# A change to a kernel

A Trainium2 kernel in raw Bass. Each change is traced through the code before it is run; then its result is given, and at the end why.

## The inputs

From the reference program:

~~~python
D_MODEL = 1024
BATCH = 1
SEQ = 512
DEPTH = 2
GRID_W = 64
CTX_LEN = 256
HEAD_DIM = 64
ATTN_DIM = D_MODEL // 2
N_Q_HEADS = ATTN_DIM // HEAD_DIM
N_KV_HEADS = N_Q_HEADS // 4
Q_PER_KV = N_Q_HEADS // N_KV_HEADS
KV_DIM = N_KV_HEADS * HEAD_DIM
GMLP_DIM = D_MODEL - ATTN_DIM
GMLP_GROUP_DIM = 128
N_GMLP_GROUPS = GMLP_DIM // GMLP_GROUP_DIM
CHUNK = 128
MIX_DIM = ATTN_DIM + GMLP_DIM
IN_DIM = ATTN_DIM + 2 * KV_DIM + 2 * GMLP_DIM
FF_DIM = 4 * D_MODEL
Q_BLOCK = 128
ROPE_THETA = 10000.0
EPS = 1e-6
N_MOD = 6
D_MIX = 1024
MLA_HEADS = 6
MLA_Q_RANK = 256
MLA_KV_RANK = 128
MLA_NOPE = 64
MLA_ROPE = 32
MLA_V = 64
POOL_WINDOWS = (2, 4, 8, 16)
POOL_GROUP = 64
POOL_WIDTH = POOL_GROUP * len(POOL_WINDOWS)
FOX_HEADS = 6
FOX_HEAD_DIM = 64
FOX_GATE_BIAS_INIT = 2.0
BLOCK_Q = 128
D_FF = 2816
IN_Q_A = MLA_Q_RANK
IN_KV_A = MLA_KV_RANK
IN_K_ROPE = MLA_ROPE
IN_POOL = POOL_WIDTH
IN_FOX_QKV = 3 * FOX_HEADS * FOX_HEAD_DIM
IN_FOX_F = FOX_HEADS
_drawn_inputs = setup_inputs
def setup_inputs(seed=0):
    out = dict(first_inputs(seed))
    for name, value in second_inputs(seed + 1).items():
        if name != "x":
            out[name + "_2"] = value
    return out
def setup_inputs(seed=0):
    import zlib
    import numpy as np
    out = dict(_drawn_inputs(seed))
    spreads = {}
    factors = {'ctx': 3.222,
     'norm1_g': 4.04,
     'q_norm_g': 8.0,
     'k_norm_g': 8.0,
     'gmlp_norm_g': 6.942,
     'b_spatial': 7.113,
     'norm2_g': 2.79,
     'ffn1_norm_2': 8.0,
     'mix_norm_2': 7.382,
     'q_a_norm_2': 8.0,
     'kv_a_norm_2': 21.626,
     'pool_scale_2': 8.0,
     'ffn2_norm_2': 8.0,
     'final_norm_2': 7.877}
    for name, (base, spread) in spreads.items():
        noise = np.random.default_rng([zlib.crc32(name.encode()), seed]).standard_normal(out[name].shape)
        drawn = base * np.exp(spread * noise) if base else spread * noise
        out[name] = __import__('jax').numpy.asarray(drawn.astype(out[name].dtype))
    for name, factor in factors.items():
        out[name] = (out[name] * factor).astype(out[name].dtype)
    return out
~~~

## The kernel

This version passes the check below. Parts that the changes do not touch are left out, as marked.

~~~python
import math
import numpy as np
import concourse.bass as bass
from concourse import mybir
F32 = mybir.dt.float32
F32R = mybir.dt.float32r
ALU = mybir.AluOpType
ACT = mybir.ActivationFunctionType
AX = mybir.AxisListType
P = 128
D = 1024
KD = D // P
T = 512
C = 256
TT = T // P
CT = C // P
EPS = 1e-6
L = 2
HD = 64
# ... lines 20 to 30 left out
BANK = 512
NEG = -1e38
K_IDENT, K_AVG_D, K_AVG256, K_AVG128, K_AVG64, K_ROT64, K_ROTM, K_MASK = [i * P for i in range(8)]
# ... lines 34 to 71 left out
        for half in range(2):
# ... lines 73 to 79 left out
def build_program(nc, a, out):
    from contextlib import ExitStack
    ctx = ExitStack()
    with ctx:
        slab = ctx.enter_context(nc.sbuf_tensor("slab", [P, 53120], F32))
        at = [nc.sbuf_base - 53120 * 4]
# ... lines 86 to 125 left out
        konst = place("konst", [P, 8 * P])
        rope = place("rope", [P, 2, T])
# ... lines 128 to 151 left out
        ps = ctx.enter_context(nc.psum_tensor("ps", [P, 8 * BANK], F32))
        ident = konst[:, K_IDENT:K_IDENT + P]
        def bank(b, n=BANK):
            return ps[:, b * BANK:b * BANK + n]
        def zt(i, s="lat"):
            if s == "lat":
                return z[:, i * T:(i + 1) * T]
            return z[:, 14 * T + i * C:14 * T + (i + 1) * C]
# ... lines 160 to 164 left out
        W = {"lat": T, "ctx": C}
# ... lines 166 to 177 left out
        S = {n: ctx.enter_context(nc.semaphore(n)) for n in names + dma_names}
# ... lines 179 to 197 left out
            def at(self, name, k):
                return self.base[name] + k
# ... lines 200 to 211 left out
        for l in range(L):
            both = ("lat", "ctx")
            more = both if l < L - 1 else ("lat",)
# ... lines 215 to 248 left out
        lat = ("lat",)
        for l in range(L):
            def half(s, m):
# ... lines 252 to 315 left out
        for st in stages:
# ... lines 317 to 361 left out
        rope_tmp = zt(5)
        def squares(t, s):
            if t in (2, 3):
                return zt(8 + t, s)
            if s == "lat":
                return scr[:, 9472:9984] if t == 1 else scr[:, 8960:9472]
            return scr[:, 256:512] if t == 1 else scr[:, 0:256]
# ... lines 369 to 372 left out
        def q_sums(b, sets, i0, i1):
            nt = TT + CT * ("ctx" in sets)
            return bank(b)[:, 0:8 * nt].rearrange("p (t h) -> p t h", h=8)[:, :, 2 * i0:2 * i1]
        def q_scales(sets, i0, i1):
            nt = TT + CT * ("ctx" in sets)
            return rq[:, 0:nt, 2 * i0:2 * i1]
        def q_scale(st, u):
            hd, qt = unit(st, u)
# ... lines 381 to 443 left out
        def unit(st, u):
            pair, r = divmod(u, 2 * st.nq)
            return 2 * pair + r % 2, r // 2
# ... lines 447 to 450 left out
        def all_groups(st):
            found = []
            for u in range(st.heads * st.nq):
                for kts in key_groups(st, unit(st, u)[1]):
# ... lines 455 to 458 left out
        def copies(st, i, act):
            return sum(on_act(st, j) == act for j in range(i))
# ... lines 461 to 467 stand in the diff
        def prepares(st, u):
            pair, r = divmod(u, 2 * st.nq)
# ... lines 470 to 478 left out
        def q_rows(s, hd):
            r = 64 * (hd % 2)
            q = q_hl[hd % 4]
            return zt(hd // 2, s)[r:r + 64, :], q[r:r + 64, 0:W[s]], q[64 - r:128 - r, 0:W[s]]
# ... lines 483 to 500 left out
        def k_part(s):
            return k_all[:, C:C + T] if s == "lat" else k_all[:, 0:C]
# ... lines 503 to 515 left out
        with nc.Block() as block:
            @block.sync
            def _(sp):
                def load_chunk(st, c, slot, kt, src):
# ... lines 520 to 523 left out
                    dst = w_raw[:, slot, 0:kt * P].rearrange("p (k m) -> p k m", m=P)[:, :, off:off + width]
                    sp.dma_start(dst, src).then_inc(w_loaded[slot], 16)
# ... lines 526 to 551 left out
                for st in stages:
                    if st.kind == "setup":
                        sp.dma_start(konst[:], a["consts"][:, 0:8 * P]).then_inc(S["konst_loaded"], 16)
# ... lines 555 to 587 left out
                    elif st.kind == "linear_z2":
# ... lines 589 to 592 left out
                        for c in range(16):
# ... lines 594 to 617 left out
                            else:
                                t = Z2_TILES[c]
                                c0 = 128 * t if t < 3 else 416 + 128 * (t - 3)
# ... lines 621 to 641 left out
                    elif st.kind == "finish":
# ... lines 643 to 647 left out
                        sp.wait_ge(S["stored"], 16 * TT)
            @block.tensor
            def _(pe):
# ... lines 651 to 678 left out
                def run_linear(st, free, banks, xs, splits=None, inputs=None, sums=False):
# ... lines 680 to 687 left out
                    def first_pair(sets):
                        total = kt_of(st) * (len(sets) if inputs == "h_lo" else 1)
                        together = inputs == "h_lo" and not sums
                        if together:
# ... lines 692 to 694 left out
                            pair_done = product_pair([bank(banks["lat"] + s, W["lat"]) for s in range(2)], kt_of(st), *xs["lat"],
                                                     W["lat"], lambda k: pe.wait_ge(S["h_lo"], st.at("h_lo", k + 1 - total)))
# ... lines 697 to 741 left out
                def sums_of(st, banks, name):
                    if feeds(st):
                        pe.wait_ge(S[name], st.at(name, 7))
                        for n, b in zip(feed_ends[id(st)], banks):
                            if turned_sums(n):
# ... lines 747 to 752 stand in the diff
                        for t in rows:
                            mm = nc.tensor.transpose(bank(y_bank(t, m // 4))[:, (m % 4) * P:(m % 4 + 1) * P],
                                                     y_tile(m)[:, t * P:(t + 1) * P], ident)
                    return mm
                h = {s: (HH[s], HL[s]) for s in W}
# ... lines 758 to 761 left out
                for st in stages:
                    if st.kind == "setup":
# ... lines 764 to 767 left out
                        def turn_x(i0, i1):
                            for i in range(i0, i1):
# ... lines 770 to 776 left out
                        pe.wait_ge(S["x_loaded"], 16 * TT)
# ... lines 778 to 831 left out
                    elif st.kind == "linear_z":
                        def free(c, s):
                            pe.wait_ge(S["z_taken"], c + (st.at("z_taken", 0) + s - 1))
                        def chunk(c, name):
# ... lines 836 to 839 left out
                            return products(bank(up_banks[name] + c % 2, W[name]), c % 2, KD, hi, lo, W[name],
                                            before if c == 0 else None)
                        def g_turn(j):
                            for i, s, t in g_tiles(j, st.more):
                                mm = nc.tensor.transpose(g_bank(i, s)[:, t * P:(t + 1) * P], zt(10 + i, s)[:, t * P:(t + 1) * P], ident)
                            mm.then_inc(S["g_turned"], 1)
                        def g_mix(j):
                            pe.wait_ge(S["g_hat"], st.at("g_hat", j + 1))
                            for i, s, t in g_tiles(j, st.more):
# ... lines 849 to 865 stand in the diff
                        product_pair([bank(c, T) for c in range(2)], KD, hh_lat, hl_lat, T,
                                     lambda k: pe.wait_ge(S["h_lo"], st.at("h_lo", k + 1 - 2 * KD)))
                        for c, name in [(0, "ctx"), (1, "ctx")] + [(c, s) for c in range(2, 14) for s in st.more]:
# ... lines 869 to 872 left out
                            if name != (st.sets if c < 2 else st.more)[-1]:
                                continue
                            mm.then_inc(S["chunk_done"], 1)
                            if c == 2:
                                pe.wait_ge(S["z_taken"], st.at("z_taken", 2))
                                for s, b in (("lat", 2), ("ctx", 3)):
                                    mm = nc.tensor.matmul(bank(b, W[s]), konst[:, K_AVG64:K_AVG64 + P], squares(4, s),
                                                          start=True, stop=True)
                                mm.then_inc(S["k_ms"], 1)
                                for s, b in (("lat", 6), ("ctx", 7)):
                                    for t in range(W[s] // P):
# ... lines 884 to 902 left out
                            if c == 7 and feeds(st):
                                pe.wait_ge(S["q_fin"], st.at("q_fin", 1))
# ... lines 905 to 913 left out
                            if c in (11, 12, 13):
# ... lines 915 to 918 left out
                                pe.wait_ge(S["z_taken"], st.at("z_taken", c))
                                pe.wait_ge(S["q_fin"], st.at("q_fin", c - 10))
# ... lines 921 to 933 stand in the diff
                            pe.wait_ge(S["h_lo"], st.at("h_lo", k + 1 - KD))
                        def mla_query(hd):
# ... lines 936 to 945 left out
                        def fox_values(j):
                            pe.wait_ge(S["z_taken"], st.at("z_taken", 7 + j))
# ... lines 948 to 958 left out
                        for c in range(st.chunks):
                            pe.wait_ge(S["w_lo"], st.chunk0 + c + 1)
                            pe.wait_ge(S["z_taken"], st.at("z_taken", c - 1))
# ... lines 962 to 1021 left out
                    elif st.kind == "linear_r":
                        def taken(c, s):
                            pe.wait_ge(S["r_taken"], c + (st.at("r_taken", 0) + s - 1))
                        if st.group is None:
# ... lines 1026 to 1030 left out
                            for c in range(2):
                                pe.wait_ge(S["w_lo"], st.chunk0 + c + 1)
                                taken(0, c)
                                for k in order:
                                    if c == 0 and k in ao:
                                        pe.wait_ge(S["ao_lo"], st.at("ao_lo", ao.index(k) + 1 - len(ao)))
                                    dst = bank(down_banks["lat"] + c)
# ... lines 1038 to 1046 left out
                        elif tail(st):
                            run_linear(st, taken, down_banks, mid2, inputs="mid_lo", splits=[(0, 2, st.sets)])
                            for c in (2, 4, 6):
                                run_linear(st, taken, down_banks, mid2, splits=[(c, c + 2, st.sets)])
                                if c == 4:
                                    turn_y(st, range(4), range(TT))
# ... lines 1053 to 1058 left out
                            turn_y(st, (7,), (0, 1, 2)).then_inc(S["y_turned"], 1)
                        else:
                            run_linear(st, taken, down_banks, mid1 if st.src == "w_ff2" else mid2, inputs="mid_lo")
# ... lines 1062 to 1068 stand in the diff
                            pe.wait_ge(S["r_const"], 4)
                            pe.wait_ge(S["z_taken"], st.at("z_taken", -1))
                            pe.wait_ge(S["mla_qf"], st.at("mla_qf", 0))
# ... lines 1072 to 1078 left out
                        def scores(u):
                            hd, qt = unit(st, u)
                            n = n_keys(st, qt)
                            if st.at("p_exp", u + 1 - s_depth(st)) > 0:
# ... lines 1083 to 1089 stand in the diff
                                if qt == 0:
                                    pe.wait_ge(S["q_los"], st.at("q_los", hd - 1))
                                    pe.wait_ge(S["k_los"], st.qk.at("k_los", 2 + 2 * (hd // 4)))
                                q = q_hl[hd % 4][:, qt * P:(qt + 1) * P]
                                for c0 in range(0, n, BANK):
                                    c1 = min(n, c0 + BANK)
                                    nc.tensor.matmul(dst[:, c0:c1], q, k_hi[:, hd // 4, c0:c1], start=True, stop=False)
                                    mm = nc.tensor.matmul(dst[:, c0:c1], q, k_lo[hd // 4][:, c0:c1], start=False, stop=True)
                            else:
                                if qt == 0:
# ... lines 1100 to 1114 left out
                        def turn_p(v):
                            pe.wait_ge(S["p_norm"], st.at("p_norm", v + 1))
                            p = att_p(st, v, n_keys(st, unit(st, v)[1]))
# ... lines 1118 to 1128 left out
                        def values(v):
                            hd, qt = unit(st, v)
                            pair = hd // 2
                            done = sum(w <= v for w, _ in groups)
                            for act in (True, False):
# ... lines 1134 to 1142 stand in the diff
                            for kt in range(nk):
                                for r in range(2):
# ... lines 1145 to 1148 left out
                                    else:
                                        c0 = kt * P + 64 * r
                                        val = zt(11 + (hd - MLA_H) // 2)[:, c0:c0 + 64]
                                    mm = nc.tensor.matmul(pair_bank(st, pair)[64 * r:64 * r + 64, qt * P:(qt + 1) * P], val,
                                                          att_pt(st, v - 1 + r, kt * P, (kt + 1) * P), start=(kt == 0),
                                                          stop=(kt == nk - 1))
                            mm.then_inc(S["pv_done"], 1)
# ... lines 1156 to 1161 stand in the diff
                                values(u - lag(st) - 2)
                    elif st.kind == "finish":
                        pe.wait_ge(S["sumsq"], st.at("sumsq", 0))
                        for t in range(TT):
                            mm = nc.tensor.matmul(bank(y_bank(3, 1))[:, Y_SUMS + t:Y_SUMS + t + 1], sq_sum2[:, t * P:(t + 1) * P],
                                                  konst[:, K_AVG_D:K_AVG_D + 1], start=True, stop=True)
# ... lines 1168 to 1171 left out
            def _(act):
                def split(g, slot, kt, width=None):
# ... lines 1174 to 1178 left out
                    turn = turns(g, slot)
                    act.wait_ge(w_loaded[slot], turn)
# ... lines 1181 to 1184 left out
                def root(dst, src):
                    return nc.scalar.activation(dst, src, ACT.Sqrt, bias=eps_col[:, 0:1])
                def deferred_root(st):
                    use_table(ACT.Sqrt)
                    act.wait_ge(S["sum_ready"], st.at("sum_ready", 1))
                    root(rstd2, bank(4)).then_inc(S["root_ready"], 1)
# ... lines 1191 to 1198 left out
                def prepare(qk, s, hd):
                    if s == "lat":
                        act.wait_ge(S["q_fin"], qk.at("q_fin", 2 + hd // 2))
                    else:
                        act.wait_ge(S["z_taken"], qk.at("z_taken", 11 + hd // 2))
# ... lines 1204 to 1215 left out
                for st in stages:
                    if st.kind == "setup":
# ... lines 1218 to 1241 left out
                        def take_x(i0, i1):
                            for i in range(i0, i1):
                                act.wait_ge(S["x_turned"], i + 1)
                                t, k0 = i // 2, 4 * (i % 2)
                                dst = x_lat[:, k0:k0 + 4, t * P:(t + 1) * P] if t < TT else \
# ... lines 1247 to 1259 left out
                        hi_copy(mask_r[:], konst[:, K_MASK:K_MASK + P]).then_inc(S["r_const"], 1)
# ... lines 1261 to 1266 left out
                        act.wait_ge(S["x_copied"], 2 * TT)
                        square_x("lat", 0)
                        take_x(2 * TT, 2 * (TT + CT))
                        act.wait_ge(S["x_copied"], 2 * (TT + CT))
                        square_x("ctx", KD)
                    elif st.kind == "norm":
                        use_table(ACT.Sqrt)
                        act.wait_ge(S["sum_ready"], st.at("sum_ready", 1))
                        if st.compact:
                            n = sum(W[s] // P for s in st.sets)
                            root(rs_cols(st.sets), bank(0)[:, 0:n]).then_inc(S["root_ready"], 1)
# ... lines 1278 to 1288 left out
                    elif st.kind == "linear_z2":
                        deferred_root(st)
                        mx = st.mixer
                        for c in range(st.chunks):
# ... lines 1293 to 1296 left out
                            if 1 <= c <= 3:
                                act.wait_ge(S["z_taken"], st.at("z_taken", c))
                                nc.scalar.activation(mla_sq[c - 1], zt(Z2_TILES[c - 1]), ACT.Square).then_inc(S["mla_sq"], 1)
                            if c == 3:
                                act.wait_ge(S["mla_ms"], mx.at("mla_ms", 1))
                                root(mla_rs[1], bank(5)).then_inc(S["mla_root"], 1)
                            if c == 5:
                                act.wait_ge(S["mla_ms"], mx.at("mla_ms", 2))
                                root(mla_rs[0], bank(4)).then_inc(S["mla_root"], 1)
# ... lines 1306 to 1340 left out
                    elif st.kind == "linear_z":
# ... lines 1342 to 1352 left out
                        for c in range(st.chunks):
                            split(st.chunk0 + c + 2, c % 2, KD if c < 12 else next_kt(st))
                            if c == 3:
                                act.wait_ge(S["k_ms"], st.at("k_ms", 1))
                                root(k_rs["lat"], bank(2))
                                root(k_rs["ctx"], bank(3, C)).then_inc(S["k_root"], 1)
# ... lines 1359 to 1373 left out
                            if t <= 4:
# ... lines 1375 to 1378 left out
                                for name in sets:
                                    o = nc.scalar.activation(squares(t, name), bank(up_banks[name] + c % 2, W[name]), ACT.Square)
                            o.then_inc(S["z_taken"], 1)
# ... lines 1382 to 1387 left out
                            if c in (8, 9):
                                kv = c - 8
                                act.wait_ge(S["q_fin"], st.at("q_fin", 1))
# ... lines 1391 to 1404 stand in the diff
                                split(c + (st.chunk0 + 2 + s), s, nkt)
                                if st.prep:
# ... lines 1407 to 1428 left out
                    elif st.kind == "linear_sqrelu":
                        def pair(c, nkt):
                            for s in range(2):
# ... lines 1432 to 1439 left out
                                for name in st.sets:
                                    dst = m1h_lat if name == "lat" else m1h_ctx
# ... lines 1442 to 1500 left out
                    elif st.kind == "finish":
                        use_table(ACT.Sqrt)
                        act.wait_ge(S["sum_ready"], st.at("sum_ready", 1))
                        root(rs_col[:, 0:TT], bank(y_bank(3, 1))[:, Y_SUMS:Y_SUMS + TT]).then_inc(S["root_ready"], 1)
# ... lines 1505 to 1510 left out
            def _(dve):
                chain = [0]
                def link(ins):
                    chain[0] += 1
                    ins.then_inc(S["dve_chain"], 1)
                    dve.wait_ge(S["dve_chain"], chain[0])
# ... lines 1517 to 1523 left out
                def deferred_rstd(st):
                    dve.wait_ge(S["root_ready"], st.at("root_ready", 1))
                    nc.vector.reciprocal(rstd2, rstd2).then_inc(S["rstd_ready"], 1)
# ... lines 1527 to 1556 left out
                def add_biases():
                    while due:
# ... lines 1559 to 1569 left out
                        nc.vector.tensor_tensor(
                            mod_cols(l, blk)[:, :, 0:conds], sums[:, :, 0:conds],
                            bmod[:, 48 * l + 4 * blk:48 * l + 4 * blk + 4].unsqueeze(2).to_broadcast([P, 4, conds]), ALU.add
                            ).then_inc(S["madd"], 1)
                        if (l, blk) in ((0, 9), (1, 3), (1, 9)):
                            dve.wait_ge(S["madd"], n + 2)
                            link(gain(l, 0 if blk == 3 else 1, conds))
                def low(dst, src, hi):
                    return nc.vector.tensor_tensor(dst, src, hi.bitcast(F32), ALU.subtract)
# ... lines 1579 to 1582 left out
                def prepare2(st, n, hd):
                    for j, (x, hi, lo) in enumerate(split2_of(hd)):
                        dve.wait_ge(S["q_his"], n + j)
                        low(lo, x, hi).then_inc(S["q_los"], 1)
                    if MLA_H <= hd < MLA_H + 4:
                        o = bias_rows(hd)[0]
# ... lines 1589 to 1598 stand in the diff
                    if st.kind == "setup":
                        nc.vector.memset(eps_col[:], EPS)
# ... lines 1601 to 1606 left out
                        for i in range(2):
                            nc.vector.tensor_tensor(sel_b[64 * i:64 * i + 64, 0:FOX_H],
                                                    konst[64 * i:64 * i + 64, K_IDENT + 64 * i:K_IDENT + 64 * i + FOX_H],
                                                    konst[64 * i:64 * i + 64, K_IDENT + 64 * i + 32:K_IDENT + 64 * i + 32 + FOX_H],
                                                    ALU.add).then_inc(S["r_const"], 1)
                        dve.wait_ge(S["rows_copied"], 2)
                        link(nc.vector.tensor_scalar(pc[:, R_QK:R_QK + 2], pc[:, R_QK:R_QK + 2], HD ** -0.5, None, ALU.mult))
# ... lines 1614 to 1617 left out
                        def sum_squares(s, n0):
                            for m in range(KD):
                                dve.wait_ge(S["x_sq"], n0 + m + 1)
                                if m == 0:
                                    nc.vector.tensor_copy(sq_sum[s], x_square(n0)[:, 0:W[s]]).then_inc(S["x_sum"], 1)
# ... lines 1623 to 1633 left out
                    elif st.kind == "norm":
                        add_biases()
                        def rstd(s):
# ... lines 1637 to 1639 left out
                            nc.vector.reciprocal(rs, rs).then_inc(S["rstd_ready"], 1)
# ... lines 1641 to 1653 left out
                        if st.compact:
                            dve.wait_ge(S["root_ready"], st.at("root_ready", 1))
                            nc.vector.reciprocal(rs_cols(st.sets), rs_cols(st.sets)).then_inc(S["rs_col"], 1)
                            dve.wait_ge(S["rs_col"], st.at("rs_col", 1))
                            for i, (s, t) in enumerate([(s, t) for s in st.sets for t in range(W[s] // P)]):
                                nc.vector.tensor_scalar(rs_diag[s][:, t * P:(t + 1) * P], ident, rs_col[:, i:i + 1], float(D),
                                                        ALU.mult, ALU.mult).then_inc(S["rs_diag"], 1)
# ... lines 1661 to 1667 left out
                        for i, (m, s) in enumerate(items):
                            if i == KD and not st.compact:
                                rstd("ctx")
                            if st.to_h:
# ... lines 1672 to 1675 left out
                                nc.vector.scalar_tensor_tensor(norm_tmp[i % 2][:, 0:W[s]], X[s][:, m, :], st.a_col(s, m),
                                                               rs_home(st, s), ALU.mult, ALU.mult).then_inc(S["norm_t"], 1)
# ... lines 1678 to 1681 left out
                    elif st.kind == "linear_z":
# ... lines 1683 to 1695 left out
                        def g_rstd(j):
                            n = len(g_tiles(j, st.more))
                            dve.wait_ge(S["g_root"], st.at("g_root", j + 1))
                            link(nc.vector.reciprocal(grs[:, 0:n, :], grs[:, 0:n, :]))
                            nc.vector.scalar_tensor_tensor(gmu[:, 0:n, :], mv[:, 0:n, 0:1], -1.0, grs[:, 0:n, :], ALU.mult, ALU.mult
                                                           ).then_inc(S["g_rs"], 1)
                        def gated(j):
                            dve.wait_ge(S["g_mixed"], st.at("g_mixed", j + 1))
                            dve.wait_ge(S["z_taken"], st.at("z_taken", 8 + 2 * j))
                            for g in (2 * j, 2 * j + 1):
                                for s in st.more:
                                    nt = W[s] // P
                                    o = nc.vector.scalar_tensor_tensor(
# ... lines 1709 to 1711 left out
                                        ws_bias[:, g:g + 1, :].to_broadcast([P, nt, P]), ALU.mult, ALU.add)
                                link(o)
# ... lines 1714 to 1726 stand in the diff
                                add_biases()
                        half = len(g_tiles(0, st.more)) // 2
                        for c in range(st.chunks):
                            add_pieces(st, c)
                            split(st.chunk0 + c + 2, c % 2, KD if c < 12 else next_kt(st))
                            if c == 4:
                                dve.wait_ge(S["k_root"], st.at("k_root", 1))
                                nc.vector.reciprocal(k_rs["lat"], k_rs["lat"])
                                nc.vector.reciprocal(k_rs["ctx"], k_rs["ctx"]).then_inc(S["k_rs"], 1)
                                dve.wait_ge(S["k_rs"], st.at("k_rs", 1))
                                gk = pc[:, R_QK + 2 + st.l:R_QK + 3 + st.l]
                                nc.vector.scalar_tensor_tensor(zt(4), zt(4), gk, k_rs["lat"], ALU.mult, ALU.mult
                                                               ).then_inc(S["k_n"], 1)
                                nc.vector.scalar_tensor_tensor(k_part("ctx"), zt(4, "ctx"), gk, k_rs["ctx"], ALU.mult, ALU.mult
                                                               ).then_inc(S["k_n"], 1)
                                modulation_done(0, 7)
                            if c == 5:
                                dve.wait_ge(S["rope_loaded"], 16)
                                dve.wait_ge(S["g_turned"], st.at("g_turned", 1))
# ... lines 1746 to 1752 stand in the diff
                            if c == 8:
                                dve.wait_ge(S["ws_loaded"], st.at("ws_loaded", 80))
                                gated(0)
                            if c == 9:
                                modulation_done(2, 7)
                                dve.wait_ge(S["g_turned"], st.at("g_turned", 2))
                                g_stats(1, 0, half)
                                lower_k(st, 0)
                            if c == 10:
# ... lines 1762 to 1781 stand in the diff
                        mx = st.mixer
                        u2 = z[:, 3 * T:5 * T].rearrange("p (j t) -> p j t", j=2)
                        ft = zt(15)[0:FOX_H, :]
                        def normed(k, r, rs):
                            nc.vector.scalar_tensor_tensor(zt(k), zt(k), pc[:, r:r + 1], rs, ALU.mult, ALU.mult
                                                           ).then_inc(S["mla_n"], 1)
                        def rope_query(hd):
# ... lines 1789 to 1794 left out
                            link(nc.vector.scalar_tensor_tensor(mla_tb[64:96, :], b[96:128, :], Q_SCALE2, rope[96:128, 1, :],
                                                                ALU.mult, ALU.mult))
                            x = mla_qt[hd][64:96, :]
                            link(nc.vector.scalar_tensor_tensor(x, b[64:96, :], Q_SCALE2, rope[64:96, 0, :], ALU.mult, ALU.mult))
                            nc.vector.tensor_tensor(x, x, mla_tb[64:96, :], ALU.add).then_inc(S["mla_qf"], 1)
# ... lines 1800 to 1804 left out
                        for c in range(st.chunks):
                            if c < 14:
                                split(st.chunk0 + c + 2, c % 2, KD, z2_width(st, c + 2))
                            if c < len(Z2_TILES):
                                dve.wait_ge(S["chunk_done"], st.chunk0 + c + 1)
                                t = Z2_TILES[c]
                                if 5 <= t < 8:
                                    nc.vector.scalar_tensor_tensor(zt(t), bank(c % 2), HD ** -0.5, rstd2, ALU.mult, ALU.mult
                                                                   ).then_inc(S["z_taken"], 1)
                                else:
                                    nc.vector.tensor_tensor(zt(t), bank(c % 2), rstd2, ALU.mult).then_inc(S["z_taken"], 1)
                            else:
                                nc.vector.memset(marks[:, 0:1], 0.0).then_inc(S["z_taken"], 1)
                            if c == 3:
                                dve.wait_ge(S["z_taken"], st.at("z_taken", 4))
# ... lines 1820 to 1829 left out
                            if c == 5:
# ... lines 1831 to 1834 left out
                                nc.vector.tensor_tensor(x, x, mla_tb[64:96, :], ALU.add).then_inc(S["mla_kr"], 1)
# ... lines 1836 to 1868 left out
                    elif st.kind == "linear_r":
                        add_biases()
                        def pair(c, nkt):
                            for s in range(2):
# ... lines 1873 to 1893 left out
                                if st.prep:
# ... lines 1895 to 1897 left out
                                    nc.vector.tensor_scalar(prep_tmp[s], tile_of(x_lat, c + s), pc[:, bass.ds(c + (r + s), 1)],
                                                            None, ALU.mult).then_inc(S["norm_t"], 1)
# ... lines 1900 to 1931 left out
                    elif st.kind == "linear_glu":
                        if st.group == 0:
                            deferred_rstd(st)
                        def pair(i, nkt):
# ... lines 1936 to 1939 left out
                            nc.vector.tensor_tensor(glu_gate, bank(0), rstd2, ALU.mult).then_inc(S["gate_taken"], 1)
                            split(g0 + 3, 1, nkt)
                            dve.wait_ge(S["chunk_done"], g0 + 2)
                            nc.vector.tensor_tensor(glu_up, bank(1), rstd2, ALU.mult).then_inc(S["up_taken"], 1)
# ... lines 1944 to 1946 left out
                            nc.vector.tensor_tensor(glu_t, glu_up, glu_silu, ALU.mult).then_inc(S["t_ready"], 1)
# ... lines 1948 to 1952 left out
                    elif st.kind == "attention":
# ... lines 1954 to 1960 left out
                        for u in range(U + lag(st) + 3):
                            if u < U:
                                n = n_keys(st, unit(st, u)[1])
                                i = u % (lag(st) + 1)
                                dve.wait_ge(S["s_ready"], st.at("s_ready", u + 1))
# ... lines 1966 to 1972 stand in the diff
                            if 1 <= u <= U:
                                v = u - 1
                                i = v % (lag(st) + 1)
                                dve.wait_ge(S["p_exp"], st.at("p_exp", u))
                                nc.vector.reciprocal(rinv[:, i:i + 1], rsum[:, i:i + 1]).then_inc(S["p_inv"], 1)
# ... lines 1978 to 1991 left out
                            if u < U and prepares(st, u):
# ... lines 1993 to 1995 left out
                                else:
                                    n_prep += 2
# ... lines 1998 to 2005 stand in the diff
                        lower_out(st.heads // 2 - 1)
                    elif st.kind == "finish":
                        dve.wait_ge(S["root_ready"], st.at("root_ready", 1))
                        nc.vector.reciprocal(rs_col[:, 0:TT], rs_col[:, 0:TT]).then_inc(S["rs_col"], 1)
                        dve.wait_ge(S["rs_col"], st.at("rs_col", 1))
                        for t in range(TT):
                            dve.wait_ge(S["y_turned"], st.at("y_turned", int(t == TT - 1)))
                            nc.vector.tensor_scalar(z[:, 4096 + t * D + 512:4096 + (t + 1) * D], bank(y_bank(t, 1)), rs_col[:, t:t + 1],
                                                    None, ALU.mult).then_inc(S["y_scaled"], 1)
            @block.gpsimd
            def _(pool):
                chain = [0]
                def link(ins):
                    chain[0] += 1
                    ins.then_inc(S["pool_chain"], 1)
                    pool.wait_ge(S["pool_chain"], chain[0])
# ... lines 2022 to 2031 left out
                nc.gpsimd.memset(marks[:, 3:4], 0.0).then_inc(S["z_taken"], 2)
# ... lines 2033 to 2036 left out
                for st in stages:
# ... lines 2038 to 2048 left out
                    elif st.kind == "attention":
                        for v in range(st.heads * st.nq):
# ... lines 2051 to 2054 left out
                            nc.gpsimd.tensor_scalar(pr, pr, rinv[:, i:i + 1], 0.0, ALU.mult, ALU.add).then_inc(S["p_norm"], 1)
# ... lines 2056 to 2066 left out
                    elif st.kind == "linear_z2":
# ... lines 2068 to 2073 left out
                        pool.wait_ge(S["z_taken"], st.at("z_taken", 6))
# ... lines 2075 to 2102 left out
~~~

## The check

Each version is built for the chip and then run in the instruction-level simulator with its race detector on. The run must end, and the outputs must be finite and agree with the reference within bounds. A version can fail by a data race, a semaphore race, a deadlock, NaN or inf, wrong values, a read of memory that it has not written, or a refusal by the build. The simulator fills memory that was never written with NaN and refuses most reads of bytes that still belong to an earlier tile. The race detector takes semaphore waits and drains, with what follows from them, as order. Queue order serves between TensorE's matmuls and transposes, except in the row-tile case below; on another engine it does not order a compute instruction's write after an earlier compute instruction's read, whatever the distance. It also counts as data races, when nothing orders them, two engines on one PSUM bank and 32-partition quadrant, reads included; two matmuls from different row tiles of one tiling mode into one bank and quadrant; and two Pool instructions in which different Q7 cores both read or both write the same 16 partitions, the cores being counted from each operand's start partition. A wait on an engine's compute instruction covers its earlier compute instructions. Most reads of SBUF or PSUM bytes last written under another tensor's name are refused, padding included.

## Change 1, to the kernel above

~~~diff
--- before.py
+++ after.py
@@ -461,7 +461,7 @@
         def lag(st):
             return 3 if st.first else 4
         def s_slot(st, u, n):
-            b = 2 * (u % 2) if st.first else u % 4
+            b = 2 * ((u + 1) % 2) if st.first else u % 4
             return ps[:, b * BANK:b * BANK + n]
         def s_depth(st):
             return 2 if st.first else 4
@@ -747,6 +747,17 @@
                                 turn_sums(st, n, name)
                             else:
                                 column_sums(n, b)
+                def rotate(i):
+                    nc.tensor.matmul(bank(7), konst[:, K_ROT64:K_ROT64 + P], zt(i), start=True, stop=True
+                                     ).then_inc(S["q_rot"], 1)
+                def q_squares(qk, b, i0, i1):
+                    for s in qk.more:
+                        for t in range(W[s] // P):
+                            for i in range(i0, i1):
+                                c0 = 8 * (t + TT * (s == "ctx")) + 2 * i
+                                mm = nc.tensor.matmul(bank(b)[:, c0:c0 + 2], squares(i, s)[:, t * P:(t + 1) * P],
+                                                      konst[:, K_AVG64:K_AVG64 + P:HD], start=True, stop=True)
+                    mm.then_inc(S["q_ms"], 1)
                 def turn_y(st, tiles, rows):
                     for m in tiles:
                         pe.wait_ge(S["y_ready"], st.at("y_ready", m + 1))
@@ -849,17 +860,6 @@
                                 mm = nc.tensor.matmul(g_bank(i, s)[:, t * P:(t + 1) * P], zt(10 + i, s)[:, t * P:(t + 1) * P],
                                                       ws_t[:, i, :], start=True, stop=True)
                             mm.then_inc(S["g_mixed"], 1)
-                        def rotate(i):
-                            nc.tensor.matmul(bank(7), konst[:, K_ROT64:K_ROT64 + P], zt(i), start=True, stop=True
-                                             ).then_inc(S["q_rot"], 1)
-                        def q_squares(b, i0, i1):
-                            for s in st.more:
-                                for t in range(W[s] // P):
-                                    for i in range(i0, i1):
-                                        c0 = 8 * (t + TT * (s == "ctx")) + 2 * i
-                                        mm = nc.tensor.matmul(bank(b)[:, c0:c0 + 2], squares(i, s)[:, t * P:(t + 1) * P],
-                                                              konst[:, K_AVG64:K_AVG64 + P:HD], start=True, stop=True)
-                            mm.then_inc(S["q_ms"], 1)
                         for c in range(2):
                             pe.wait_ge(S["w_lo"], st.chunk0 + c + 1)
                             free(c, 0)
@@ -921,13 +921,9 @@
                                 rotate(c - 11)
                             if c == 13:
                                 pe.wait_ge(S["gm_t"], st.at("gm_t", 4))
-                                q_squares(2, 0, 3)
+                                q_squares(st, 6, 0, 3)
                         if feeds(st):
                             column_sums(3, 3)
-                        pe.wait_ge(S["z_taken"], st.at("z_taken", 14))
-                        pe.wait_ge(S["q_fin"], st.at("q_fin", 4))
-                        rotate(3)
-                        q_squares(6, 3, 4)
                     elif st.kind == "linear_z2":
                         mx = st.mixer
                         def h_ready(k):
@@ -1062,7 +1058,7 @@
                         sums_of(st, (2, 6), "r_taken")
                     elif st.kind == "attention":
                         if st.first:
-                            pe.wait_ge(S["z_taken"], st.at("z_taken", 0))
+                            pe.wait_ge(S["z_taken"], st.at("z_taken", -1))
                             pe.wait_ge(S["gm_t"], st.at("gm_t", 0))
                             pe.wait_ge(S["v_copied"], st.at("v_copied", 0))
                         else:
@@ -1083,7 +1079,8 @@
                                 pe.wait_ge(S["p_exp"], st.at("p_exp", u + 1 - s_depth(st)))
                             dst = s_slot(st, u, n)
                             if st.first and u == 1:
-                                pe.wait_ge(S["q_root"], st.at("q_root", -1))
+                                if n > BANK:
+                                    pe.wait_ge(S["z_taken"], st.qk.at("z_taken", 14))
                                 if st.l == 0:
                                     pe.wait_ge(S["madd"], 5)
                             if st.first:
@@ -1134,9 +1131,10 @@
                                 n = "pt_act" if act else "pt_dve"
                                 if copies(st, done, act):
                                     pe.wait_ge(S[n], st.at(n, copies(st, done, act)))
-                            if st.first and pair == 0 and qt == 0:
-                                pe.wait_ge(S["q_fin"], st.at("q_fin", 0))
-                                pe.wait_ge(S["q_root"], st.at("q_root", 0))
+                            if st.first and pair < 2 and qt == 0:
+                                pe.wait_ge(S["q_root"], st.qk.at("q_root", 2))
+                                if pair == 1:
+                                    pe.wait_ge(S["q_fin"], st.qk.at("q_fin", 5))
                             if qt == 0 and st.at("ao_lo", pair - 1) > 0:
                                 pe.wait_ge(S["ao_lo"], st.at("ao_lo", pair - 1))
                             nk = n_keys(st, qt) // P
@@ -1156,6 +1154,13 @@
                         for u in range(U + lag(st) + 2):
                             if u < U:
                                 scores(u)
+                            if st.first and st.last_keys and u == 1:
+                                pe.wait_ge(S["z_taken"], st.qk.at("z_taken", 14))
+                                pe.wait_ge(S["q_root"], st.qk.at("q_root", 1))
+                                q_squares(st.qk, 6, 3, 4)
+                            if st.first and st.last_keys and u == 3:
+                                pe.wait_ge(S["q_fin"], st.qk.at("q_fin", 4))
+                                rotate(3)
                             if 0 <= u - lag(st) < U:
                                 turn_p(u - lag(st))
                             if u - lag(st) - 2 >= 0 and (u - lag(st)) % 2:
@@ -1391,14 +1396,14 @@
                                 for half in range(2):
                                     hi_copy(k_hi[64 * half:64 * half + 64, kv, :], k_all[64 * kv:64 * kv + 64, :]
                                             ).then_inc(S["k_his"], 1)
-                            if c == 13:
+                            if c == 12:
                                 if feeds(st):
                                     act.wait_ge(S["fd_free"], 16)
                                 for hd in range(2):
                                     prepare(st, "ctx" if "ctx" in st.more else "lat", hd)
-                        for i0, i1, b in ((0, 3, 2), (3, 4, 6)):
+                        for i0, i1 in ((0, 3), (3, 4)):
                             act.wait_ge(S["q_ms"], st.at("q_ms", 1 + i0 // 3))
-                            root(q_scales(st.more, i0, i1), q_sums(b, st.more, i0, i1)).then_inc(S["q_root"], 1)
+                            root(q_scales(st.more, i0, i1), q_sums(6, st.more, i0, i1)).then_inc(S["q_root"], 1)
                     elif st.kind == "linear_r":
                         def pair(c, nkt):
                             for s in range(2):
@@ -1589,10 +1594,21 @@
                         dve.wait_ge(S["o_zero"], st.at("o_zero", hd - MLA_H + 1))
                         low(split2(hd)[2][o + 32:o + 32 + FOX_H], zt(15)[0:FOX_H, :], fox_cr[0:FOX_H, :]
                             ).then_inc(S["c_lo"], 1)
-                def lower_k(qk, kv):
+                def turn(qk, i, n, dst):
+                    dve.wait_ge(S["q_rot"], qk.at("q_rot", n + 1))
+                    if n:
+                        dve.wait_ge(S["q_fin"], qk.at("q_fin", n))
+                    link(nc.vector.tensor_tensor(rope_tmp, bank(7), rope[:, 1, :], ALU.mult))
+                    link(nc.vector.tensor_tensor(zt(i), zt(i), rope[:, 0, :], ALU.mult))
+                    nc.vector.tensor_tensor(dst, zt(i), rope_tmp, ALU.add).then_inc(S["q_fin"], 1)
+                def q_reciprocals(qk, i0, i1):
+                    dve.wait_ge(S["q_root"], qk.at("q_root", 1 + i0 // 3))
+                    x = q_scales(qk.more, i0, i1)
+                    nc.vector.reciprocal(x, x).then_inc(S["q_rs"], 1)
+                def lower_k(qk, kv, halves=(0, 1)):
                     own = slice(64 * kv, 64 * kv + 64)
                     dve.wait_ge(S["k_his"], qk.at("k_his", 2 * kv + 2))
-                    for half in range(2):
+                    for half in halves:
                         low(k_lo[kv][64 * half:64 * half + 64, :], k_all[own, :], k_hi[own, kv, :]
                             ).then_inc(S["k_los"], 1)
                 for st in stages:
@@ -1714,13 +1730,6 @@
                                 for s in st.more:
                                     o = nc.vector.tensor_tensor(zt(6 + g, s), zt(10 + g, s), zt(6 + g, s), ALU.mult)
                                 o.then_inc(S["gm_t"], 1)
-                        def turn(i, n, dst, st=st):
-                            dve.wait_ge(S["q_rot"], st.at("q_rot", n + 1))
-                            if n:
-                                dve.wait_ge(S["q_fin"], st.at("q_fin", n))
-                            link(nc.vector.tensor_tensor(rope_tmp, bank(7), rope[:, 1, :], ALU.mult))
-                            link(nc.vector.tensor_tensor(zt(i), zt(i), rope[:, 0, :], ALU.mult))
-                            nc.vector.tensor_tensor(dst, zt(i), rope_tmp, ALU.add).then_inc(S["q_fin"], 1)
                         def modulation_done(n, b):
                             if feeds(st):
                                 due.append((feed_ends[id(st)][n], b))
@@ -1746,7 +1755,7 @@
                                 g_stats(0, 0, half)
                             if c == 6:
                                 g_stats(0, half, 2 * half)
-                                turn(4, 0, k_part("lat"))
+                                turn(st, 4, 0, k_part("lat"))
                             if c == 7:
                                 g_rstd(0)
                                 modulation_done(1, 7)
@@ -1762,20 +1771,14 @@
                                 g_stats(1, half, 2 * half)
                             if c == 11:
                                 g_rstd(1)
-                                turn(0, 1, zt(0))
+                                turn(st, 0, 1, zt(0))
                             if c == 12:
                                 gated(1)
-                                turn(1, 2, zt(1))
+                                turn(st, 1, 2, zt(1))
                             if c == 13:
-                                turn(2, 3, zt(2))
                                 for hd in range(2):
                                     prepare(st.at("q_his", hd + 1), "ctx" if "ctx" in st.more else "lat", hd)
-                        for i0, i1 in ((0, 3), (3, 4)):
-                            dve.wait_ge(S["q_root"], st.at("q_root", 1 + i0 // 3))
-                            x = q_scales(st.more, i0, i1)
-                            nc.vector.reciprocal(x, x).then_inc(S["q_rs"], 1)
-                            if i0 == 0:
-                                turn(3, 4, zt(3))
+                        q_reciprocals(st, 0, 3)
                         modulation_done(3, 3)
                     elif st.kind == "linear_z2":
                         deferred_rstd(st)
@@ -1966,7 +1969,9 @@
                                 o = nc.vector.tensor_reduce(nmax[:, i:i + 1], s_slot(st, u, n), AX.X, ALU.max, negate=True)
                                 if st.first:
                                     if u == 0:
-                                        dve.wait_ge(S["q_rs"], st.at("q_rs", 0))
+                                        dve.wait_ge(S["q_rs"], st.qk.at("q_rs", 1))
+                                    if unit(st, u)[0] == 6 and unit(st, u)[1] == 0:
+                                        dve.wait_ge(S["q_rs"], st.qk.at("q_rs", 2))
                                     link(o)
                                     o = nc.vector.tensor_tensor(nmax[:, i:i + 1], nmax[:, i:i + 1], q_scale(st, u), ALU.mult)
                                 o.then_inc(S["s_max"], 1)
@@ -1998,8 +2003,15 @@
                                     prepare2(st, st.at("q_his", n_prep - 1), prepares(st, u))
                             if not st.first and u in (3, 4):
                                 split(st.chunk0 + u - 3, u - 3, KD)
-                            if st.first and st.last_keys and u == 2:
-                                lower_k(st.qk, 1)
+                            if st.first and st.last_keys:
+                                if u == 1:
+                                    turn(st.qk, 2, 3, zt(2))
+                                if u == 2:
+                                    q_reciprocals(st.qk, 3, 4)
+                                if u == 3:
+                                    turn(st.qk, 3, 4, zt(3))
+                                if u in (4, 5):
+                                    lower_k(st.qk, 1, (u - 4,))
                             v = u - lag(st) - 3
                             if 0 <= v < U - 1 and pair_ends(st, v):
                                 lower_out(v // (2 * st.nq))
~~~

### Trace

1. Hunks in order.
- `s_slot`: in first-block attention, even units move to PSUM banks 2,3 and odd units to 0,1.
- `rotate` and `q_squares` are hoisted, and `q_squares` takes `qk`.
- linear_z on TensorE: the first `q_squares` goes to bank 6 instead of 2. The tail (`z_taken` 14, `q_fin` 4, `rotate(3)`, second squares) is removed.
- Attention on TensorE: the start wait drops to `z_taken` -1. At u==1 the `q_root` -1 wait is replaced by `z_taken` 14 if n > 512. The `values` waits change. The second squares go after scores(1) and `rotate(3)` after scores(3).
- ScalarE: `prepare` moves from c==13 to c==12, and both roots read bank 6.
- VectorE: `turn` and `q_reciprocals` are hoisted. `turn` of tiles 2 and 3 and the second reciprocal move to attention u=1, 3, 2. `lower_k(…,1)` is split over u=4,5, and `q_rs` waits are added.

2. Which attention stage comes first after linear_z? `prepare(st, "ctx" if "ctx" in st.more else "lat", hd)` indicates ctx in layer 0 and lat in layer 1. The constructor of `last_keys` is left out. TensorE needs `k_los` 4 for head 4 in whichever stage runs first, and the old `lower_k(st.qk, 1)` sat under `st.first and st.last_keys`, so the flag must be set on that stage. The new `if n > BANK` fits ctx having 256 keys; lat has up to 768.

3. Bank of scores(0). It now writes bank 2, and also bank 3 if n > 512. The old wait on `q_root` -1 protected sums in bank 2, but those sums are now in bank 6. Bank 3 also holds `column_sums(3, 3)`, read by VectorE for `modulation_done(3, 3)`, and `pe.wait_ge(S["madd"], 5)` still sits at u==1. Does scores(0) overwrite it? In layer 0 the first stage is ctx, so dst covers `b * BANK : b * BANK + 256`, bank 2 only. Bank 3 is first touched by the lat stage, behind that u==1 wait. The `madd` wait is restricted to `st.l == 0`, and the passing version wrote banks 2,3 at u==1 in layer 1 without it. That leaves the question of whether layer 1 feeds anything: `(l, blk)` pairs stop at l=1, whose columns layer 1 itself consumes, which agrees with feeding in layer 0 only. `feeds` itself is left out.

4. Bank of scores(1). It writes bank 0 for n=256. The last reader of bank 0 is chunk 12, `z_taken` 13, which is `st.at("z_taken", -1)` at the start. For n=768 it also writes bank 1, read by chunk 13, and `z_taken` 14 is waited on there. The ctx up bank of chunk 13 could matter to `turn_p`, but the new u==1 block waits for `z_taken` 14 before turn_p(0) at u=3.

5. Stage change ctx to lat. Ctx has 16 units, with unit 14 in bank 2 and unit 15 in bank 0. Lat unit 0 waits on `st.at("p_exp", -1)`, which covers unit 14; unit 1 waits on 0, which covers unit 15. Since 16 is even, parity holds. Before linear_r, `turn_p` of the last unit waited on its `p_norm`, so banks 0 to 3 have been read.

6. Bank 6. At c==13 TensorE waits on `gm_t` 4, so `gated(1)` has read its mixing results. It then writes columns 8t+2i for i=0..2 and raises `q_ms` to 1. ScalarE roots them (`q_root` 1). The second squares wait on `q_root` 1 and then write columns for i=3, so no concurrent access to the bank follows. Each matmul has start=True; the PSUM page of the Trainium skill says this clears bits, not data, and nothing accumulates here anyway. The second root reads only columns 6:8, after `q_ms` 2.

7. Could this form a cycle? ScalarE finishes linear_z only with `q_ms` 2, which TensorE issues after scores(1). scores(0) and scores(1) wait on older `p_exp` only (depth 2). `z_taken` 14 comes from ScalarE's c=13, before its roots, and `q_root` 1 needs `q_ms` 1 from c==13. `madd` 5 needs VectorE past `q_reciprocals(st, 0, 3)`, which needs `q_root` 1 alone. All are reachable, and then `p_exp` 1 proceeds.

8. Rotation order.
- TensorE at c=13 issues `rotate(2)`, giving `q_rot` 4, after `q_fin` 3 from VectorE's c==12.
- VectorE at u=1 waits for `s_ready` 2 and `p_exp` 1, then turns tile 2, giving `q_fin` 4.
- TensorE at u=3 passes scores(3) on `p_exp` 2, waits for `q_fin` 4, and issues `rotate(3)`, giving `q_rot` 5.
- VectorE at u=3 of the ctx stage needs `s_ready` 4 and `p_exp` 3, both available without anything after the rotate, then gives `q_fin` 5.

Bank 7 is reused only after its reader. zt(3) was written by ScalarE under `z_taken` 14, which TensorE waited for before q_rot 5, so VectorE inherits the order.

9. `values`. Odd v: v=1 first, at u=6, pair 0, qt 0, waiting on `q_root` 2. Ctx pair 1 starts at unit 4 and v=5 waits on `q_fin` 5, produced at VectorE u=3. `pair_bank` is left out; the waits match pair 0 in bank 6 and pair 1 in bank 7, and together the old waits covered both banks. The u=6 visit follows VectorE's u=3, so there is no hang.

10. Operand bytes. `squares(3, s)` is zt(11), now read during attention. Could ScalarE's exponentials overwrite it? Every ScalarE attention write follows its wait on `q_ms` 2, which those matmuls raise. `rope_tmp` is zt(5), now written at u=1 and u=3. Where `att_p` and `att_pt` live is left out, so an overlap cannot be read off. The V tile was already overwritten there by the earlier turns.

11. Scales. `q_rs` 1 covers columns 0:6, heads 0 to 5. Pair 3 begins with head 6, qt 0, and VectorE waits there for `q_rs` 2, its own earlier instruction from u=2. ScalarE takes the scale after `s_max`, which follows. Root and reciprocal on columns 6:8 are disjoint from live columns.

12. `prepare` at c==12. Lat needs `q_fin` 2 (VectorE c==11); ctx needs `z_taken` 11. The `fd_free` 16 wait now precedes ScalarE's chunk 13. TensorE's chunk 13 needs `z_taken` up to 13, already raised, and VectorE's c=13 `add_pieces` comes before its `q_his` wait. So even a last feed release at c=13 or in `column_sums(3, 3)` is reachable. The address of `q_hl` is left out; whether it shares bytes still read by chunk 13 cannot be told.

13. Later heads in lat: head 4 needs `q_fin` 4, from u=1, and is needed from unit 16 on. Ctx heads read zt(…, "ctx"), which no turn touches. `lower_k` gives `k_los` 3 and 4 at u=4,5, while head 4 is first scored at unit 8 (ctx). Partition ranges and operands are as before.

14. Weighing: no printed line gives a fault. The riskiest new access is the scores(0) write to banks 2,3, closed by the move of the sums to bank 6, the `gm_t` wait and the 256-key ctx stage ahead of the `madd` wait. What remains is unseen placement of `q_hl` and the P buffers against zt(5). The forecast is a pass; failing that, a data race.

Verdict before the run: it passes the check (chance of passing: 77 in 100).

### Result

The version passed the check. It also gave the right result on a Trainium2 chip.

## Why change 1 passed

A near version failed with a data race:

~~~text
PsumBankConflict: PSUM bank conflict (core 0): PE WRITE(ps) and the earlier Activation READ(ps) both use PSUM bank 1, partitions 0-31, and nothing orders them: the earlier instruction is Activation instruction #590 and engine PE is only synchronized with Activation instructions through #588.
Prior Instruction I-13498 : ACT Activation wait:S[gm_t]>=6 out=[dt.float32@z_64_set+5632:[[10752, 128], [1, 512]]] in=[dt.float32@ps_set+512:[[4096, 128], [1, 512]], 0, 1, 0] func=ActivationFunctionType.Square  update:S[z_taken]++1
[cut]
~~~

From that version to this one:

~~~diff
--- before.py
+++ after.py
@@ -462,5 +462,5 @@
             return 3 if st.first else 4
         def s_slot(st, u, n):
-            b = 2 * (u % 2) if st.first else u % 4
+            b = 2 * ((u + 1) % 2) if st.first else u % 4
             return ps[:, b * BANK:b * BANK + n]
         def s_depth(st):
@@ -922,5 +922,5 @@
                             if c == 13:
                                 pe.wait_ge(S["gm_t"], st.at("gm_t", 4))
-                                q_squares(st, 2, 0, 3)
+                                q_squares(st, 6, 0, 3)
                         if feeds(st):
                             column_sums(3, 3)
@@ -1080,5 +1080,6 @@
                             dst = s_slot(st, u, n)
                             if st.first and u == 1:
-                                pe.wait_ge(S["q_root"], st.qk.at("q_root", 1))
+                                if n > BANK:
+                                    pe.wait_ge(S["z_taken"], st.qk.at("z_taken", 14))
                                 if st.l == 0:
                                     pe.wait_ge(S["madd"], 5)
@@ -1156,4 +1157,5 @@
                             if st.first and st.last_keys and u == 1:
                                 pe.wait_ge(S["z_taken"], st.qk.at("z_taken", 14))
+                                pe.wait_ge(S["q_root"], st.qk.at("q_root", 1))
                                 q_squares(st.qk, 6, 3, 4)
                             if st.first and st.last_keys and u == 3:
@@ -1400,7 +1402,7 @@
                                 for hd in range(2):
                                     prepare(st, "ctx" if "ctx" in st.more else "lat", hd)
-                        for i0, i1, b in ((0, 3, 2), (3, 4, 6)):
+                        for i0, i1 in ((0, 3), (3, 4)):
                             act.wait_ge(S["q_ms"], st.at("q_ms", 1 + i0 // 3))
-                            root(q_scales(st.more, i0, i1), q_sums(b, st.more, i0, i1)).then_inc(S["q_root"], 1)
+                            root(q_scales(st.more, i0, i1), q_sums(6, st.more, i0, i1)).then_inc(S["q_root"], 1)
                     elif st.kind == "linear_r":
                         def pair(c, nkt):
~~~

The easiest place to break was the start of attention in layer 1. The loosened start wait, `st.at("z_taken", -1)`, covers only 13 of the 14 `z_taken` counts. ScalarE's last chunk may therefore still be reading bank 1 when scores(0) is issued.

In the near version `b = 2 * (u % 2)` put scores(0) at bank 0. With more than 512 keys its second `c0` block ran into bank 1, with no wait on `z_taken` 14. The message shows this: a PE write to bank 1 against a Square reading `ps_set+512` and writing `z_64_set+5632` = zt(11), which is chunk 13's `squares(3, "lat")`. Its `gm_t` value of 6 exceeds layer 0's 4, so the layer is 1. There lat likely comes first. In layer 0 the 256-key ctx stage stays inside one bank.

Here `b = 2 * ((u + 1) % 2)` sends scores(0) to banks 2 and 3. Banks 0 and 1 are first written by scores(1), behind `if n > BANK:` and the wait on `z_taken` 14.

Bank 2 is free because the first query sums moved to bank 6. The second sums share that bank and wait on `q_root` 1, after ScalarE's first root has read it.

The rule is in the check's text and in the PSUM page of the Trainium skill: two engines on one bank and quadrant must be ordered.

The trace in hindsight. Step 4 decided it: bank 1 is "read by chunk 13, and `z_taken` 14 is waited on there". Steps 3 and 6 close the moved slot and the shared bank 6.

Step 14 named the scores(0) write to banks 2 and 3 as the riskiest. The near run shows that the conflict lay in bank 1, in layer 1, which step 4 covers.

Step 3 rested on the unseen `feeds`, step 9 on the unseen `pair_bank`, step 10 on the unseen P buffers, and step 12 on the unseen address of `q_hl`. Step 8's writer of zt(3) is not printed either. The pass settles these for the simulator. The chip's right result is a separate run.

To carry over. When a wait before a multi-bank PSUM write is lowered by one count, list every bank that the widest case of the first write covers, in each layer, and check that the last reader of each is under a wait. When two sets of sums are merged into one bank, check that the second write waits for the first read.
